# A change to a kernel

A Trainium2 kernel in raw Bass. Each change is traced through the code before it is run; then its result is given, and at the end why.

## The inputs

From the reference program:

~~~python
D_MODEL = 1024
BATCH = 1
SEQ = 256
DEPTH = 2
GRID_W = 64
ROPE_THETA = 10000.0
Q_BLOCK = 128
EPS = 1e-6
PLE_DIM = 256
MLA_HEADS = 8
MLA_Q_LORA = 256
MLA_KV_LORA = 128
MLA_NOPE = 64
MLA_ROPE = 32
MLA_V = 64
GLA_HEADS = 4
GLA_DK = 64
GLA_DV = 128
GLA_GATE_RANK = 16
GLA_GATE_NORM = 16.0
GLA_CHUNK = 64
GQA_HEADS = 16
GQA_KV_HEADS = 4
GQA_HEAD_DIM = 64
N_EXPERTS = 16
EC_CAPACITY_FACTOR = 2
EXPERT_FF = 1024
D_MIX = MLA_HEADS * MLA_V + GLA_HEADS * GLA_DV
EVEN_SPLITS = (MLA_Q_LORA, MLA_KV_LORA, MLA_ROPE,
               GLA_HEADS * GLA_DK, GLA_HEADS * GLA_DK, GLA_HEADS * GLA_DV,
               2 * GLA_GATE_RANK, GLA_HEADS * GLA_DV)
ODD_SPLITS = (GQA_HEADS * GQA_HEAD_DIM, GQA_KV_HEADS * GQA_HEAD_DIM, GQA_KV_HEADS * GQA_HEAD_DIM)
N_EVEN = (DEPTH + 1) // 2
N_ODD = DEPTH // 2
DEEPNORM_ALPHA = (2.0 * DEPTH) ** 0.25
DEEPNORM_BETA = (8.0 * DEPTH) ** -0.25
HEAD_DIM = 64
RET_HEADS = (3 * D_MODEL // 8) // HEAD_DIM
RET_CHUNK = 256
MOBA_TOPK = 3
def setup_inputs(seed=0):
    out = dict(first_inputs(seed))
    for name, value in second_inputs(seed + 1).items():
        if name != "x":
            out[name + "_2"] = value
    return out
def setup_inputs(seed=0):
    import zlib
    import numpy as np
    out = dict(_drawn_inputs(seed))
    spreads = {}
    factors = {'mla_q_norm': 8.0,
     'mla_kv_norm': 8.0,
     'gla_gate_w_fwd': 3.378,
     'gla_gate_b_fwd': 6.922,
     'gla_gate_w_bwd': 3.218,
     'gla_gate_b_bwd': 6.989,
     'gla_norm': 8.0,
     'gqa_q_norm': 8.0,
     'gqa_k_norm': 8.0,
     'ple_gate_b': 8.0,
     'ffn1_norm_2': 3.975,
     'conv_b_2': 2.946,
     'conv_ln_g_2': 28.35,
     'conv_ln_b_2': 26.001,
     'ffn2_norm_2': 5.069,
     'final_norm_2': 7.46,
     'mix_norm_2': 3.729}
    for name, (base, spread) in spreads.items():
        noise = np.random.default_rng([zlib.crc32(name.encode()), seed]).standard_normal(out[name].shape)
        drawn = base * np.exp(spread * noise) if base else spread * noise
        out[name] = __import__('jax').numpy.asarray(drawn.astype(out[name].dtype))
    for name, factor in factors.items():
        out[name] = (out[name] * factor).astype(out[name].dtype)
    return out
~~~

## The kernel

This version passes the check below. Parts that the changes do not touch are left out, as marked.

~~~python
import concourse.bass as bass
import concourse.mybir as mybir
import numpy as np
from concourse.alu_op_type import AluOpType as ALU
F32 = mybir.dt.float32
BF16 = mybir.dt.bfloat16
I32 = mybir.dt.int32
F32R = mybir.dt.float32r
ACT = mybir.ActivationFunctionType
AX = mybir.AxisListType.X
P = 128
SEQ = 256
TILES = SEQ // P
D = 1024
DC = D // P
DEPTH = 2
EPS = 1e-6
# ... lines 18 to 20 left out
MLA_HEADS, NOPE, V_DIM = 8, 64, 64
MLA_QK = NOPE + ROPE_A
GLA_HEADS, DK, DV, RANK, CHUNK = 4, 64, 128, 16, 64
N_CHUNKS = SEQ // CHUNK
GLA_WIDTH = GLA_HEADS * DK
GATE_NORM = 16.0
# ... lines 27 to 35 left out
GQA_HEADS, KV_HEADS, HD = 16, 4, 64
ODD_IN = (GQA_HEADS + 2 * KV_HEADS) * HD
# ... lines 38 to 46 left out
F_GROUPS = D_FF // FG
ROT_RET, ROT_MOBA = HD // 2, HD // 8
WEIGHT_SLOTS, SLOT = 6, 4096
def axial_tables(rot_dim):
    row = np.repeat(np.arange(SEQ // 64, dtype=np.float32), 64)
    col = np.tile(np.arange(64, dtype=np.float32), SEQ // 64)
    half = rot_dim // 2
    inv = (np.float32(10000.0) ** (-np.arange(0, half, 2, dtype=np.float32) / half)).astype(np.float32)
    ang = np.concatenate([row[:, None] * inv, col[:, None] * inv], axis=-1)
    return np.stack([np.cos(ang), np.sin(ang)], axis=1).astype(np.float32)
def shape_constants():
    m, l = np.arange(P)[:, None], np.arange(P)[None, :]
    same = (m // CHUNK) == (l // CHUNK)
    tri = np.stack([same & (m <= l), same & (m >= l), same & (m > l), same & (m < l)], axis=1)
    heads = np.arange(RET_HEADS, dtype=np.float32)
    log_gamma = np.log1p(-np.exp2(-5.0 - heads)).astype(np.float32)
    km, qc = np.arange(SEQ)[:, None], np.arange(SEQ)[None, :]
    rel = (qc - km).astype(np.float32)
    decay = np.where(rel >= 0, np.exp(log_gamma[:, None, None] * np.maximum(rel, 0.0)), 0.0) * HD ** -0.5
    ret_inv = np.float32(10000.0) ** (-np.linspace(0.0, 1.0, ROT_RET, dtype=np.float32))
    moba_inv = np.float32(500000.0) ** (-np.arange(ROT_MOBA, dtype=np.float32) / ROT_MOBA)
    f = np.float32
    return {
        "c_ident": np.eye(P, dtype=f),
# ... lines 71 to 73 left out
        "c_slots": np.arange(1, CAP + 1, dtype=f)[None, :],
        "c_causal": np.where(l <= m, 0.0, -1e30).astype(f),
        "c_decay": decay.astype(f).reshape(RET_HEADS, TILES, P, SEQ),
        "c_inv_freq": np.concatenate([ret_inv, moba_inv]).astype(f)[None, :],
        "c_group_mean": (((m // HD) == (l // HD)) / HD).astype(f),
    }
class Signal:
    def __init__(self, nc, name):
        self.sem = nc.alloc_semaphore(name)
        self.base = 0
    def at(self, n):
        return self.base + n
    def advance(self, n):
        self.base += n
class Chain:
    def __init__(self, nc, name):
        self.sem = nc.alloc_semaphore(name)
        self.steps = 0
    def link(self, engine, instruction):
        self.steps += 1
        instruction.then_inc(self.sem, 1)
        engine.wait_ge(self.sem, self.steps)
class WeightStream:
# ... lines 97 to 108 left out
    def take(self, n):
        self.taken += n
        return self.taken - n
    def slot(self, u):
        return self.ring[:, u % WEIGHT_SLOTS, :]
    def load(self, sp, u, index):
        for dst, src in self.units[u][0](self.slot(u), index):
            sp.dma_start(dst, src).then_inc(self.arrived[u % WEIGHT_SLOTS], 16)
    def issue(self, sp):
        for u in range(self.issued, min(self.taken + WEIGHT_SLOTS, len(self.units))):
            if u >= WEIGHT_SLOTS:
                sp.wait_ge(self.used, u - WEIGHT_SLOTS + 1)
            self.load(sp, u, self.units[u][1])
# ... lines 122 to 126 left out
def plan_weights(nc, stream, t):
    def matrix(w, n, leading=0):
        widths = [min(BANK, n - n0) for n0 in range(0, n, BANK)]
        for i, width in enumerate(widths):
            n0 = i * BANK - leading if i * BANK >= leading else n - leading + i * BANK
            def loads(slot, n0, width=width, w=w):
                rows = w.shape[0] // P
                dst = slot[:, 0:rows * width].rearrange("p (c n) -> p c n", c=rows)
                return [(dst, columns_of(w, n0, width))]
# ... lines 136 to 140 left out
    def ple_projection(slot, layer):
        return [(slot[:, 0:2 * D].rearrange("p (c n) -> p c n", c=2),
                 t["ple_w"][layer].rearrange("(c p) n -> p c n", p=P))]
    def experts(layer):
        def up_half(name, which):
            def loads(slot, e):
                w = t[name][layer, bass.ds(e, 1)].rearrange("e (p h c) f -> p (e h) (c f)", p=P, h=2)
                return [(slot, w[:, which, :])]
            return loads
        def down_half(which):
            def loads(slot, e):
                w = t["w2"][layer, bass.ds(e, 1)].rearrange("e (j p i) n -> p (e j) (i n)", p=P, i=2)
# ... lines 153 to 159 left out
    def ffn(which, layer):
        wg, wu, wd = (t[f"ffn{which}_{k}_2"] for k in ("wg", "wu", "wd"))
        def up(slot, f0):
            halves = slot.rearrange("p (h c f) -> p h c f", h=2, c=DC)
            return [(halves[:, h], w[layer, :, bass.ds(f0, FG)].rearrange("(c p) f -> p c f", p=P))
                    for h, w in enumerate((wg, wu))]
        def down(slot, f0):
            return [(slot[:, 0:2 * D].rearrange("p (c n) -> p c n", c=2),
                     wd[layer, bass.ds(f0, FG), :].rearrange("(c p) n -> p c n", p=P))]
# ... lines 169 to 171 left out
    for layer in range(DEPTH):
        if layer % 2 == 0:
# ... lines 174 to 177 left out
        matrix(t["w_o"][layer], D)
        matrix(t["ple_gate_w"][layer], D)
        stream.add(ple_projection, layer)
        experts(layer)
    for layer in range(DEPTH):
        ffn(1, layer)
        matrix(t["w_in_2"][layer], IN_2, 2 * CONV_W)
        matrix(t["w_out_2"][layer], D)
        ffn(2, layer)
def build_program(nc, t, out):
    address = {}
    def sb(name, *dims, dtype=F32):
        made = nc.alloc_sbuf_tensor(name, [P, *dims], dtype)
        address[name] = nc.sbuf_base - int(np.prod(dims)) * (2 if dtype == BF16 else 4)
        return made
    ring = sb("weight_ring", WEIGHT_SLOTS, SLOT)
    x = sb("x", TILES, D)
    x_cols = sb("x_cols", DC, SEQ)
    mix_cols = sb("mix_cols", DC, SEQ)
    assert address["mix_cols"] == address["x_cols"] + 4 * DC * SEQ
    ln_params = sb("ln_params", 2, D)
    ident = sb("ident", P)
    chunk_masks = sb("chunk_masks", 4, P)
# ... lines 201 to 206 stand in the diff
    routers = sb("routers", DEPTH, DC, EXPERTS)
    stat = sb("stat", 128)
    arena_size = 18552
    arena = sb("arena", arena_size)
    def over(name, below, word, *dims):
        return nc.alloc_sbuf_tensor_at(name, [P, *dims], F32R, offset=address[below] + 4 * word)
# ... lines 213 to 230 left out
    ps = nc.alloc_psum_tensor("psum", [P, 8, BANK], F32)
    signals = {}
    def signal(name):
        if name not in signals:
            signals[name] = Signal(nc, name)
        return signals[name]
    dve_chain, act_chain, pool_chain = (Chain(nc, n) for n in ("dve_chain", "act_chain", "pool_chain"))
# ... lines 238 to 243 left out
    class Arena:
        def __init__(self, at=0):
            self.at = at
        def take(self, *dims):
            n = int(np.prod(dims))
            assert self.at + n <= arena_size, (self.at, n)
            flat = arena[:, self.at:self.at + n]
            self.at += n
            if len(dims) == 1:
                return flat
            names = "abcd"[:len(dims)]
            spec = f"p ({' '.join(names)}) -> p {' '.join(names)}"
            return flat.rearrange(spec, **dict(zip(names[1:], dims[1:])))
    def load_params(sp, *pairs):
        for dst, src in pairs:
            sp.dma_start(dst, src, allow_slow_non_contiguous=True).then_inc(params.sem, 16)
            params_count[0] += 16
    def setup_ready(engine):
        engine.wait_ge(setup_loaded.sem, 32)
    def params_ready(engine):
        engine.wait_ge(params.sem, params_count[0])
    def spread(row):
        return row.partition_broadcast(P) if len(row.shape) == 1 else row.broadcast_to([P, row.shape[-1]])
    def setup(block):
        @block.sync
        def _(sp):
            sp.dma_start(ident[:, :], t["c_ident"]).then_inc(setup_loaded.sem, 16)
# ... lines 271 to 275 left out
    def load_constants(sp):
        load_params(
            sp,
            (chunk_masks[:, :, :], t["c_chunk_masks"]),
            (rope_mla[:, :, :, :], t["c_rope_mla"].rearrange("(a p) k f -> p a k f", p=P)),
            (rope_gqa[:, :, :, :], t["c_rope_gqa"].rearrange("(a p) k f -> p a k f", p=P)),
        )
# ... lines 283 to 288 stand in the diff
        for _ in range(n):
            pe.matmul(ps[:, SPARE_BANK, :], zeros_bf[:, 0:P], zeros_bf[:, :], start=True, stop=True)
    columns_made, gains_loaded = signal("columns_made"), signal("gains_loaded")
    x_written = signal("x_tiles_written")
    def column_steps(src, high, low, gain=None, root_diag=None, roots_ready=None, rows_ready=None, idle=(0, 0, 0)):
        turned, kept = signal("columns_turned"), signal("columns_high_kept")
        def place(c, a):
            return ps[:, c // 2, (c % 2) * SEQ + a * P:(c % 2) * SEQ + (a + 1) * P]
        def turn(pe):
# ... lines 298 to 301 left out
            if roots_ready is not None:
                pe.wait_ge(roots_ready.sem, roots_ready.at(1))
                for c in range(DC):
                    for a in range(TILES):
                        last = pe.matmul(place(c, a), src[:, a, c * P:(c + 1) * P], root_diag[:, a, :],
                                         start=True, stop=True)
                    if c % 2:
                        last.then_inc(turned.sem, 1)
                return
            for a in range(TILES):
# ... lines 312 to 315 left out
                for c in range(DC):
                    last = pe.transpose(place(c, a), src[:, a, c * P:(c + 1) * P], ident[:, :])
                    if c % 2 and a == TILES - 1:
                        last.then_inc(turned.sem, 1)
            idle_products(pe, idle[2])
        def keep_high(act):
            if gain is not None:
                act.wait_ge(gains_loaded.sem, gains_loaded.at(16))
            for b in range(DC // 2):
                act.wait_ge(turned.sem, turned.at(b + 1))
                if gain is None:
                    last = act.copy(high[:, 2 * b:2 * b + 2, :], ps[:, b, :].rearrange("p (c q) -> p c q", c=2))
                else:
                    for c in (2 * b, 2 * b + 1):
                        last = act.activation(high[:, c, :], ps[:, b, c % 2 * SEQ:c % 2 * SEQ + SEQ], ACT.Copy,
                                              scale=gain[:, c:c + 1])
# ... lines 332 to 346 left out
    def close_columns():
        signal("columns_turned").advance(DC // 2), signal("columns_high_kept").advance(DC // 2)
        columns_made.advance(DC // 2)
    def columns_ready(engine, banks=DC // 2):
        engine.wait_ge(columns_made.sem, columns_made.at(banks - DC // 2))
    def to_columns(block, src, high, low, first_high, load, first_low=None, rows_ready=None, cast_first=False,
                   idle=(0, 0, 0)):
        turn, keep_high, keep_low = column_steps(src, high, low, rows_ready=rows_ready, idle=idle)
        @block.sync
        def _(sp):
            load(sp)
# ... lines 358 to 373 left out
    class PartedProducts:
# ... lines 375 to 387 left out
        def part_high(self, act, i, half):
# ... lines 389 to 393 left out
            src = self.raw(i, half)
            act.copy(self.w_hi[:, half, 0:src.shape[-1]], src).then_inc(self.high.sem, 1)
        def part_low(self, dve, i, half):
            src = self.raw(i, half)
            dve.wait_ge(self.high.sem, self.high.at(2 * i + half + 1))
            dve.tensor_tensor(self.w_lo[:, half, 0:src.shape[-1]], src, self.w_hi[:, half, 0:src.shape[-1]].bitcast(F32),
# ... lines 400 to 402 left out
        def products(self, pe, i, only=None):
            width = self.width(i)
            for half in (range(2) if only is None else (only,)):
                high, low = (w[:, half, 0:DC // 2 * width].rearrange("p (c n) -> p c n", c=DC // 2) for w in
                             (self.w_hi, self.w_lo))
                for w_part, x_parts in ((high, (self.x_high, self.x_low)), (low, (self.x_high,))):
                    if w_part is high:
# ... lines 410 to 412 left out
                        elif i == 0:
                            columns_ready(pe, DC // 4 * (half + 1))
                    elif half == 0:
# ... lines 416 to 432 left out
        def wait(self, engine, i):
            engine.wait_ge(self.done.sem, self.done.at(2 * i + 2))
        def close(self):
            self.high.advance(2 * self.units), self.low.advance(self.units), self.done.advance(2 * self.units)
    def projection(n, banks=(4, 5, 6, 7, 0, 1, 2, 3)):
        return PartedProducts(stream.taken, n, x_hi, x_lo, banks, freed=signal("projection_kept"))
    def project(block, job, dst, leading=0, extra=None, activated=None, more_loads=None):
        n, units, banks, freed = job.n, job.units, job.banks, job.freed
        stream.take(units)
        extra, activated = extra or {}, activated or {}
        nothing = lambda engine, k: None
# ... lines 444 to 449 left out
        def _(pe):
            for k in range(2 * units):
                job.products(pe, k // 2, k % 2)
                extra.get("tensor", nothing)(pe, k)
        @block.scalar
        def _(act):
            def keep(i):
                job.wait(act, i)
                n0 = i * BANK - leading if i * BANK >= leading else n - leading + i * BANK
                for a in range(TILES):
                    bank = ps[:, banks[(TILES * i + a) % len(banks)], 0:job.width(i)]
                    split, function = activated.get(n0, (0, None))
                    if function is None:
                        last = act.copy(dst[:, a, n0:n0 + job.width(i)], bank)
                    else:
                        act.copy(dst[:, a, n0:n0 + split], bank[:, 0:split])
                        last = act.activation(dst[:, a, n0 + split:n0 + job.width(i)], bank[:, split:], function)
                    last.then_inc(freed.sem, 1)
            for k in range(2 * units):
# ... lines 469 to 472 left out
                extra.get("scalar", nothing)(act, k)
            keep(units - 1)
        @block.vector
        def _(dve):
            for k in range(2 * units):
                job.part_low(dve, k // 2, k % 2)
                extra.get("vector", nothing)(dve, k)
        if "gpsimd" in extra:
            @block.gpsimd
            def _(pool):
                extra["gpsimd"](pool)
# ... lines 484 to 489 left out
    def rotate(engine, first, second, cos, sin, scratch, chain=dve_chain):
# ... lines 491 to 499 left out
    def layer_norm_steps(dve, y, stats, wanted, got, offset, centred):
# ... lines 501 to 508 left out
        for a in range(TILES):
# ... lines 510 to 512 left out
            dve.tensor_tensor(x[:, a, :], y[:, a, :], ln_params[:, 1, :], ALU.add).then_inc(x_written.sem, 1)
# ... lines 514 to 519 left out
    def tile_ready(engine, a):
        engine.wait_ge(x_written.sem, x_written.at(a + 1 - TILES))
    def layer_norm_centre(act, y, stats, got, centred):
        act.wait_ge(got.sem, got.at(1))
        act.activation(y[:, 1, :], y[:, 1, :], ACT.Identity, scale=stats[:, 1, 14:15],
                       bias=stats[:, 1, 15:16]).then_inc(centred.sem, 1)
# ... lines 526 to 592 left out
    def attention(block, heads, q_of, k_of, v_of, mix_head, scale, masked, mem, beside=None, row_scale=None,
# ... lines 594 to 599 left out
        scores, norm, turned, kept, summed, stored = (signal(s) for s in (
# ... lines 601 to 613 left out
        def _(pe):
# ... lines 615 to 622 left out
            def turn(h):
# ... lines 624 to 630 left out
                last.then_inc(turned.sem, 1)
# ... lines 632 to 653 left out
        def _(dve):
            def peaks(h):
                dve.wait_ge(scores.sem, scores.at(h + 1))
                src = ps[:, bank(h), :].rearrange("p (a k) -> p a k", a=TILES)
                if masked:
                    if h >= deep:
                        dve.wait_ge(turned.sem, turned.at(h - deep + 1))
# ... lines 661 to 701 left out
        def _(act):
            def exps(h):
                act.wait_ge(peak.sem, peak.at(h + 1))
                if h >= deep:
                    act.wait_ge(turned.sem, turned.at(h - deep + 1))
                for a in range(TILES):
                    src = e_buf[:, h % deep, a, 0:keys(a)] if masked else ps[:, bank(h), a * SEQ:(a + 1) * SEQ]
                    act.activation(e_buf[:, h % deep, a, 0:keys(a)], src, ACT.Exp,
                                   bias=small[:, h % deep, a, 1:2],
                                   scale=scale if row_scale is None else row_scale(h)[:, a, :],
                                   accum_out=small[:, h % deep, a, 2:3]).then_inc(expd.sem, 1)
            def keep(h):
                act.wait_ge(turned.sem, turned.at(h + 1))
# ... lines 715 to 759 left out
    def latent_attention(h):
        base = TILES * EVEN_IN
        mem = Arena(base)
# ... lines 763 to 766 left out
        k_cols = mem.take(MLA_HEADS, SEQ)
# ... lines 768 to 780 left out
        squared, rooted, scaled, turned, taken, ready, kept, qk_made = (signal(s) for s in (
# ... lines 782 to 786 left out
        with nc.Block() as block:
# ... lines 788 to 797 left out
            def _(act):
# ... lines 799 to 806 left out
                for a in range(TILES):
                    act.activation(latent[:, a, 0:Q_LORA], h[:, a, O_CQ:O_CQ + Q_LORA], ACT.Copy,
                                   scale=roots[:, a:a + 1])
                    last = act.activation(latent[:, a, Q_LORA:], h[:, a, O_CKV:O_CKV + KV_LORA], ACT.Copy,
                                          scale=roots[:, 2 + a:3 + a])
                last.then_inc(scaled.sem, 1)
                params_ready(act)
                for c in range(3):
                    act.wait_ge(turned.sem, turned.at(c + 1))
                    last = act.activation(latent_cols[:, c, :], ps[:, c, 0:SEQ], ACT.Copy,
                                          scale=norm_cols[:, c:c + 1])
# ... lines 818 to 820 left out
                act.activation(soft, soft, ACT.Ln, bias=1.0).then_inc(soft_made.sem, 1)
# ... lines 822 to 834 left out
                for g in range(MLA_HEADS):
                    act.wait_ge(turned.sem, turned.at(3 + g + 1))
                    dst = (q_cols if g < 4 else k_cols)[0:MLA_QK, 2 * (g % 4):2 * (g % 4) + 2, :]
# ... lines 838 to 847 left out
            def _(pe):
# ... lines 849 to 853 left out
                for c in range(3):
# ... lines 855 to 857 left out
                    last.then_inc(turned.sem, 1)
# ... lines 859 to 882 left out
                for g in range(MLA_HEADS):
                    src = q if g < 4 else k
# ... lines 885 to 887 left out
                    last.then_inc(turned.sem, 1)
# ... lines 889 to 919 left out
        squared.advance(1), rooted.advance(1), scaled.advance(1), turned.advance(3 + MLA_HEADS)
        taken.advance(1), ready.advance(1), kept.advance(TILES), qk_made.advance(1)
        for s in (cleared, lr_turned, lr_kept, gate_logits, logits_taken, soft_made):
            s.advance(1)
        with nc.Block() as block:
            attention(block, MLA_HEADS, lambda i: q_cols[0:MLA_QK, i, :], lambda i: k_cols[0:MLA_QK, i, :],
                      lambda i, b: kv[:, b, i, NOPE:], 0, MLA_QK ** -0.5, False, Arena(mem_att))
        return base, log_a, gla_gain
    def gla(h, base, log_a, gain):
        mem = Arena(base)
# ... lines 930 to 941 left out
        turned, taken, cums, exps, scaled, tails = (signal(s) for s in (
            "columns_turned", "columns_taken", "decays_summed", "decay_factors", "columns_decayed",
            "decayed_keys"))
        silus, gains, ups, states, atts, masked, outs, squares, rooted, normed, mixed = (signal(s) for s in (
# ... lines 946 to 949 left out
        with nc.Block() as block:
# ... lines 951 to 954 left out
            def _(pe):
                for i, off in enumerate((O_GQ, O_GK)):
                    for pr in range(pairs):
                        for a in range(TILES):
                            last = pe.transpose(ps[:, 1 + i, pr * SEQ + a * P:pr * SEQ + (a + 1) * P],
                                                h[:, a, off + pr * P:off + (pr + 1) * P], ident[:, :])
                last.then_inc(turned.sem, 1)
                for d in range(2):
                    for pr in range(pairs):
                        for a in range(TILES):
                            last = pe.matmul(ps[:, 5 + d, pr * SEQ + a * P:pr * SEQ + (a + 1) * P],
                                             log_a[:, a, d * width + pr * P:d * width + (pr + 1) * P],
                                             chunk_masks[:, d, :], start=True, stop=True)
                    last.then_inc(cums.sem, 1)
                for a in range(TILES):
                    for d in range(2):
                        last = pe.matmul(ps[:, 7 * a, d * width:(d + 1) * width], chunk_masks[:, 2 + d, :],
# ... lines 972 to 1014 left out
                for c in range(GLA_HEADS):
                    for a in range(TILES):
                        last = pe.transpose(ps[:, c // 2, c % 2 * SEQ + a * P:c % 2 * SEQ + (a + 1) * P],
                                            o[:, a, c * P:(c + 1) * P], ident[:, :])
                last.then_inc(mixed.sem, 1)
            @block.scalar
            def _(act):
                act.activation(gate, h[:, :, O_GR:O_GR + GLA_HEADS * DV], ACT.Silu).then_inc(silus.sem, 1)
                act.wait_ge(turned.sem, turned.at(1))
                act.activation(qk_cols[:, 0], ps[:, 1, :].rearrange("p (c q) -> p c q", c=pairs), ACT.Copy,
                               scale=DK ** -0.5)
                act.copy(qk_cols[:, 1], ps[:, 2, :].rearrange("p (c q) -> p c q", c=pairs)).then_inc(taken.sem, 1)
                for d in range(2):
                    act.wait_ge(cums.sem, cums.at(d + 1))
                    cum = ps[:, 5 + d, :].rearrange("p (c q) -> p c q", c=pairs)
                    act.activation(up[:, d], cum, ACT.Exp, scale=1.0 / GATE_NORM)
                    act.activation(down[:, d], cum, ACT.Exp, scale=-1.0 / GATE_NORM).then_inc(exps.sem, 1)
                act.wait_ge(cums.sem, cums.at(3))
                for a in range(TILES):
                    last = act.activation(tail[:, a], ps[:, 7 * a, :].rearrange("p (d f) -> p d f", d=2), ACT.Exp,
                                          scale=1.0 / GATE_NORM)
                last.then_inc(exps.sem, 1)
                act.wait_ge(outs.sem, outs.at(1))
                for a in range(TILES):
                    for hd in range(GLA_HEADS):
                        last = act.activation(scrap, ps[:, 4 + 2 * a + hd % 2, hd // 2 * DV:hd // 2 * DV + DV],
                                              ACT.Square, accum_out=sums[:, GLA_HEADS * a + hd:GLA_HEADS * a + hd + 1])
                        act_chain.link(act, last)
                act.copy(sums[:, 0:1], sums[:, 0:1]).then_inc(squares.sem, 1)
                act.wait_ge(mixed.sem, mixed.at(1))
                for c in range(0, GLA_HEADS, 2):
                    act.copy(mix_cols[:, 4 + c:6 + c, :], ps[:, c // 2, :].rearrange("p (c q) -> p c q", c=2))
# ... lines 1047 to 1051 left out
            def _(dve):
                params_ready(dve)
# ... lines 1054 to 1069 left out
                for g in range(4):
                    dve.wait_ge(atts.sem, atts.at(g + 1))
                    mask = chunk_masks[:, g // 2:g // 2 + 1, :].broadcast_to([P, 4, P])
# ... lines 1073 to 1076 left out
                for step in range(N_CHUNKS - 1):
                    for d in range(2):
                        n = order[d][step]
                        nxt, end = (n + 1, (n + 1) * CHUNK - 1) if d == 0 else (n - 1, n * CHUNK)
                        for pr in range(pairs):
                            update = ps[:, 2 * d + pr + 4 * (n % 2), n // 2 * DV:n // 2 * DV + DV]
                            if step == 0:
# ... lines 1084 to 1088 left out
                    if step < N_CHUNKS - 2:
# ... lines 1090 to 1097 left out
                            scalar=roots[:, GLA_HEADS * a + hd:GLA_HEADS * a + hd + 1], in1=gate[:, a, cols],
                            op0=ALU.mult, op1=ALU.mult)
                last.then_inc(normed.sem, 1)
        scaled.advance(2), cums.advance(3), exps.advance(3)
        for s in (turned, taken, tails, silus, ups, states, outs, squares, rooted,
                  normed, mixed):
# ... lines 1104 to 1119 stand in the diff
            c2 = float(np.float32(np.round((two_pi - c1) * 2 ** 20) / 2 ** 20))
# ... lines 1121 to 1130 stand in the diff
            for c in (c1, c2, c3):
                dve_chain.link(dve, dve.scalar_tensor_tensor(out=angle, in0=turns, scalar=-c, in1=angle,
                                                             op0=ALU.mult, op1=ALU.add))
            dve.tensor_scalar(angle, angle, 3.1415925, -3.1415925, ALU.min, ALU.max).then_inc(self.reduced.sem, 1)
        def sines(self, act):
# ... lines 1136 to 1142 stand in the diff
        q_cols = mem.take(GQA_HEADS // 2, SEQ)
        k_cols = mem.take(KV_HEADS, SEQ)
        mem = Arena(MIX_LO_AT)
# ... lines 1146 to 1152 stand in the diff
        mem = Arena(PARTS_AT)
        k_twice = Arena(TILES * ODD_IN + half_heads // 2 * SEQ).take(TILES, KV_HEADS, 2, HD)
        job = projection(ODD_IN)
        kept = job.freed
# ... lines 1157 to 1166 stand in the diff
            "q_heads_rotated", "columns_turned", "q_columns_kept"))
        starts = [K0, 0, half_heads * HD]
        count = [KV_HEADS, half_heads, half_heads]
        def heads_of(g):
            return h[:, :, starts[g]:starts[g] + count[g] * HD].rearrange("p a (h d) -> p a h d", d=HD)
        def stat_of(g, base):
# ... lines 1173 to 1180 left out
        def sum_heads(dve, g):
            n = TILES * count[g]
            dve.wait_ge(squared.sem, squared.at(g + 1))
            dve.tensor_reduce(stat_of(g, 0), squares[:, 0:n * HD].rearrange("p (h d) -> p h d", d=HD), AX,
                              ALU.add).then_inc(summed.sem, 1)
        def root_heads(pool, g):
            pool.wait_ge(summed.sem, summed.at(g + 1))
            root, n = stat_of(g, 64), TILES * count[g]
            a, b = (1.0 / HD, EPS) if g == 0 else (1.0, HD * EPS)
# ... lines 1190 to 1196 stand in the diff
                    last = dve.tensor_tensor(rope_gained[:, which, i].rearrange("p (a f) -> p a f", a=TILES),
                                             rope_gqa[:, :, i // 2, :], gain.broadcast_to([P, TILES, HD // 2]), ALU.mult)
            last.then_inc(tables_gained.sem, 1)
        def rotate_heads(dve, g):
            heads, n = heads_of(g), count[g]
            dve.wait_ge(kept.sem, kept.at(TILES * (g + 1)))
            dve.wait_ge(tables_gained.sem, tables_gained.at(1))
# ... lines 1204 to 1215 left out
        def finish_keys(dve):
            dve_chain.link(dve, rotate_heads(dve, 0))
            dve.wait_ge(rooted.sem, rooted.at(1))
            root = stat_of(0, 64).rearrange("p (a h u) -> p a h u", a=TILES, u=1)
            for a in range(TILES):
                last = dve.tensor_tensor(k_twice[:, a], heads_of(0)[:, a].rearrange("p h (u d) -> p h u d", u=1)
                                         .broadcast_to([P, KV_HEADS, 2, HD]),
                                         root[:, a].rearrange("p h (u v) -> p h u v", u=1)
                                         .broadcast_to([P, KV_HEADS, 2, HD]), ALU.mult)
            last.then_inc(doubled.sem, 1)
        def turn_queries(pe, chunks, bank):
            for i, c in enumerate(chunks):
                for a in range(TILES):
                    last = pe.transpose(ps[:, bank, i * SEQ + a * P:i * SEQ + (a + 1) * P],
                                        h[:, a, c * P:(c + 1) * P], ident[:, :])
            last.then_inc(turned.sem, 1)
        def place_queries(act, chunk, bank, nth):
# ... lines 1233 to 1258 stand in the diff
        class Queries:
# ... lines 1260 to 1291 stand in the diff
                    place_queries(act, 6, 5, 6)
            @staticmethod
# ... lines 1294 to 1300 stand in the diff
                elif step == 13:
                    stored = signal("values_kept")
                    dve.wait_ge(stored.sem, stored.at(4))
                    part_mix(dve, 0)
            @staticmethod
            def gpsimd(pool):
# ... lines 1307 to 1313 left out
        def rotate_last(pool):
# ... lines 1315 to 1319 left out
            pool.wait_ge(rotated.sem, rotated.at(1))
# ... lines 1321 to 1325 left out
            pool.tensor_tensor(second, fs, sc, ALU.add).then_inc(rotated.sem, 1)
        def query_scale(i):
            g, n = 1 + i // half_heads, i % half_heads
            return stat_of(g, 64).rearrange("p (a h) -> p a h", a=TILES)[:, :, n:n + 1]
        group = GQA_HEADS // KV_HEADS
        half = lambda i: slice(i % 2 * HD, i % 2 * HD + HD)
        attention(block, GQA_HEADS, lambda i: q_cols[half(i), i // 2, :], lambda i: k_cols[half(i), i // group, :],
                  lambda i, b: h[:, b, V0 + i // group * HD:V0 + (i // group + 1) * HD], 0, None, False, mem,
# ... lines 1334 to 1340 stand in the diff
        spread_back = mem.take(EXPERTS, SEQ)
        assert mem.at == REST_AT
        rest = mem.take(TILES, D)
        tokens_now = mem.take(DC, CAP)
        back_now = mem.take(SEQ)
# ... lines 1346 to 1354 left out
        router = routers[:, layer]
# ... lines 1356 to 1363 left out
        bias = Arena(loop_end - D).take(D)
# ... lines 1365 to 1370 left out
        def router_high_part(act):
            act.wait_ge(routers_loaded.sem, 16 * DEPTH)
            act.wait_ge(mixed.sem, mixed.at(0))
            act.copy(router_hi[:, :, :], router).then_inc(router_high.sem, 1)
        def router_low(dve):
            dve.wait_ge(router_high.sem, router_high.at(1))
            dve.tensor_tensor(router_lo[:, :, :], router, router_hi[:, :, :].bitcast(F32),
# ... lines 1378 to 1383 stand in the diff
            tile_ready(sp, 1)
            load_params(sp, (ln_params[:, 0, :], spread(t["ln2_g"][layer])),
                        (ln_params[:, 1, :], spread(t["ln2_b"][layer])))
        to_columns(block, x, gate_hi, gate_lo, router_high_part, load, router_low, rows_ready=tile_ready,
                   cast_first=True, idle=(26, 6, 8))
        stream.take(2)
        ple_unit = stream.take(1)
        logits, affs, turned, ranked, turned_back, hot, gathered, kept, four, spread_s = (signal(s) for s in (
# ... lines 1392 to 1403 left out
        def _(pe):
# ... lines 1405 to 1413 left out
            for a in range(TILES):
                last = pe.transpose(ps[:, 3, a * EXPERTS:(a + 1) * EXPERTS], left[0:EXPERTS, a * P:(a + 1) * P],
                                    ident[0:EXPERTS, 0:EXPERTS])
            last.then_inc(logits.sem, 1)
            params_ready(pe)
            for c in range(2):
                for a in range(TILES):
                    last = pe.transpose(ps[:, 1, c * SEQ + a * P:c * SEQ + (a + 1) * P],
                                        p_tokens[:, a, c * P:(c + 1) * P], ident[:, :])
# ... lines 1423 to 1425 left out
            for a in range(TILES):
                last = pe.transpose(ps[0:EXPERTS, 2, a * P:(a + 1) * P], aff[:, a, :], ident[:, :])
            last.then_inc(turned.sem, 1)
# ... lines 1429 to 1431 left out
            for a in range(TILES):
                last = pe.transpose(ps[:, 3, a * EXPERTS:(a + 1) * EXPERTS], rank[0:EXPERTS, a * P:(a + 1) * P],
                                    ident[0:EXPERTS, 0:EXPERTS])
# ... lines 1435 to 1447 left out
            for g in range(EXPERTS // 2):
# ... lines 1449 to 1452 left out
                for i in range(2):
                    for a in range(TILES):
                        last = pe.transpose(ps[:, g % 4, i * SEQ + a * P:i * SEQ + (a + 1) * P],
                                            four_hot[a][:, 2 * g + i].rearrange("p j s -> p (j s)"), ident[:, :])
# ... lines 1457 to 1468 left out
        def _(act):
            act.copy(rows_hi[:, :, :], x[:, :, :]).then_inc(rows_high.sem, 1)
            act.wait_ge(maxed.sem, maxed.at(1))
            act.activation(aff, aff, ACT.Exp).then_inc(exped.sem, 1)
            act.wait_ge(ple_p.sem, ple_p.at(1))
            act.copy(p_cols, ps[:, 1, :].rearrange("p (c q) -> p c q", c=2)).then_inc(ple_pk.sem, 1)
            for half in range(2):
                job.part_high(act, 1, half)
            for c in range(DC):
                act.wait_ge(gathered.sem, gathered.at(c + 1))
                act.copy(picked_cols[:, c], ps[:, c % 4, :].rearrange("p (e s) -> p e s", e=EXPERTS)
                         ).then_inc(kept.sem, 1)
            for g in range(EXPERTS // 2):
                act.wait_ge(spread_s.sem, spread_s.at(g + 1))
                act.copy(spread_back[:, 2 * g:2 * g + 2, :], ps[:, g % 4, :].rearrange("p (e q) -> p e q", e=2)
# ... lines 1484 to 1490 left out
        def _(dve):
# ... lines 1492 to 1508 left out
            dve.wait_ge(turned.sem, turned.at(1))
# ... lines 1510 to 1521 left out
            params_ready(dve)
# ... lines 1523 to 1541 left out
            for h in range(2):
                for a in range(TILES):
                    cols = slice(h * BANK, (h + 1) * BANK)
                    dve.tensor_tensor(rest[:, a, cols], bias[:, cols], ps[:, 4 + 2 * h + a, :],
# ... lines 1546 to 1559 left out
        for s in (logits, affs, turned, ranked, turned_back, hot, exped, ple_p, ple_pk, logit_rows, logit_kept,
                  router_high, router_low_kept):
            s.advance(1)
        job.close()
        rows_high.advance(1), maxed.advance(1), ones_made.advance(1), four.advance(2)
        biased.advance(4), ple_s.advance(4), ple_v.advance(3), ple_added.advance(1)
        gathered.advance(DC), kept.advance(DC), spread_s.advance(EXPERTS // 2), spread_kept.advance(EXPERTS // 2)
# ... lines 1567 to 1627 left out
        def _(act):
            with act.Fori(0, EXPERTS) as e:
# ... lines 1630 to 1632 left out
                act.copy(hc, ps[:, 4, 0:2 * P].rearrange("p (i q) -> p i q", i=2)).then_inc(h_kept.sem, 1)
                act.wait_ge(used, e * 6 + (first + 6))
                act.copy(partial[:, 0:BANK], ps[:, 6, :]).then_inc(part_0.sem, 1)
# ... lines 1636 to 1695 left out
    def rms_columns(block, gain_row, diag_at, idle, more_high=None, more_params=()):
# ... lines 1697 to 1701 left out
        def _(sp):
            columns_ready(sp)
            sp.dma_start(norm_cols[:, :], gain_row.rearrange("(c p) -> p c", p=P),
                         allow_slow_non_contiguous=True).then_inc(gains_loaded.sem, 16)
# ... lines 1706 to 1733 left out
    def first_ffn_high(act):
        stream.wait(act, stream.taken)
        act.copy(up_hi[:, 0], ffn_up_weights(stream.taken)[:, :, :, 0:P]).then_inc(signal("up_high_kept").sem, 1)
    def ffn(block, gain_row, next_high, idle=20):
        mem = Arena(13312)
# ... lines 1739 to 1757 left out
        def arrived(engine, u, r):
            value = stream.value[u]
            step = stream.value[u + WEIGHT_SLOTS] - value if u + WEIGHT_SLOTS < first + 2 * F_GROUPS else 0
            engine.wait_ge(stream.arrived[u % WEIGHT_SLOTS], shifted(r, step, value))
# ... lines 1762 to 1764 left out
        def all_steps(engine, step, last, before_loop=None):
# ... lines 1766 to 1774 left out
        def _(sp):
            def reload(u, r):
                sp.wait_ge(used, r * WEIGHT_SLOTS + (u - WEIGHT_SLOTS + 1))
                for dst, src in stream.units[u][0](stream.slot(u), r * (WEIGHT_SLOTS // 2 * FG) + stream.units[u][1]):
                    sp.dma_start(dst, src).then_inc(stream.arrived[u % WEIGHT_SLOTS], 16)
# ... lines 1780 to 1786 left out
        def _(pe):
# ... lines 1788 to 1832 left out
            def step(k, r):
# ... lines 1834 to 1839 left out
        def _(act):
            def high_up(k, r):
# ... lines 1842 to 1845 left out
                act.copy(up_hi[:, k % 2], up_weights(k)).then_inc(hi_up.sem, 1)
            def high_down(k, r):
# ... lines 1848 to 1851 left out
                act.copy(down_hi[:, k % 2], down_weights(k)).then_inc(hi_down.sem, 1)
            def step(k, r):
# ... lines 1854 to 1864 left out
        def _(dve):
# ... lines 1866 to 1889 left out
            def step(k, r):
# ... lines 1891 to 1918 left out
    def second_mixer(block, layer):
        mem = Arena()
# ... lines 1921 to 1930 left out
        after = mem.at
# ... lines 1932 to 2001 left out
        def heads():
            turned, rotated_ret, rotated_moba = (signal(s) for s in (
# ... lines 2004 to 2006 left out
            with nc.Block() as block:
# ... lines 2008 to 2018 left out
                def _(act):
# ... lines 2020 to 2022 left out
                    act.activation(conv_root, ps[:, 7, :].rearrange("p (c q) -> p c q", c=2), ACT.Sqrt,
                                   bias=EPS).then_inc(rooted.sem, 1)
                    for g in range(n_chunks // 2):
                        act.wait_ge(turned.sem, turned.at(g + 1))
# ... lines 2027 to 2043 left out
                def _(pe):
# ... lines 2045 to 2049 left out
                    for g in range(n_chunks // 2):
# ... lines 2051 to 2059 left out
                        last.then_inc(turned.sem, 1)
# ... lines 2061 to 2074 left out
            class Retention:
# ... lines 2076 to 2138 left out
                def scalar(act, step):
                    if step == -1:
                        params_ready(act)
                        act.wait_ge(scaled.sem, scaled.at(1))
                        for c in range(2):
                            act.activation(mix_cols[:, 2 * rc + c, :], centred[:, c, :], ACT.Silu,
                                           scale=conv_norm[:, 0, c:c + 1], bias=conv_norm[:, 1, c:c + 1])
# ... lines 2146 to 2196 left out
    def final_norm(block):
# ... lines 2198 to 2215 left out
        def _(dve):
            params_ready(dve)
            dve.wait_ge(rooted.sem, rooted.at(1))
            for a in range(TILES):
                dve.scalar_tensor_tensor(out=normed[:, a, :], in0=x[:, a, :], scalar=roots[:, a:a + 1],
                                         in1=ln_params[:, 0, :], op0=ALU.mult, op1=ALU.mult).then_inc(done.sem, 1)
# ... lines 2222 to 2266 left out
~~~

## The check

Each version is built for the chip and then run in the instruction-level simulator with its race detector on. The run must end, and the outputs must be finite and agree with the reference within bounds. A version can fail by a data race, a semaphore race, a deadlock, NaN or inf, wrong values, a read of memory that it has not written, or a refusal by the build. The simulator fills memory that was never written with NaN and refuses most reads of bytes that still belong to an earlier tile.

## Change 1, to the kernel above

~~~diff
--- before.py
+++ after.py
@@ -201,6 +201,8 @@
     rope_mla = sb("rope_mla", TILES, 2, ROPE_A // 2)
     rope_gqa = sb("rope_gqa", TILES, 2, HD // 2)
     causal, group_mean = chunk_masks[:, 0, :], chunk_masks[:, 1, :]
+    gqa_gains, inverse_frequencies = chunk_masks[:, 2, :], chunk_masks[:, 3, 0:ROT_RET + ROT_MOBA]
+    pos_i = sb("positions", TILES, dtype=I32)
     zeros_bf = sb("zeros_bf", BANK, dtype=BF16)
     half_power = sb("half_power", 32)
     norm_cols = sb("norm_cols", DC)
@@ -283,6 +285,14 @@
         for layer in range(DEPTH):
             sp.dma_start(routers[:, layer], t["router_w"][layer].rearrange("(c p) e -> p c e", p=P)
                          ).then_inc(routers_loaded.sem, 16)
+    odd_loaded = signal("odd_constants_loaded")
+    def load_odd_constants(sp):
+        for dst, src in ((gqa_gains[:, 0:HD], spread(t["gqa_q_norm"][0])), (gqa_gains[:, HD:2 * HD], spread(t["gqa_k_norm"][0])),
+                         (pos_i[:, :], t["positions_2"][0].rearrange("(a p) -> p a", p=P)),
+                         (inverse_frequencies, spread(t["c_inv_freq"]))):
+            sp.dma_start(dst, src, allow_slow_non_contiguous=True).then_inc(odd_loaded.sem, 16)
+    def odd_constants_ready(engine):
+        engine.wait_ge(odd_loaded.sem, 64)
     zeros_made = signal("zeros_made")
     SPARE_BANK = 7
     def idle_products(pe, n):
@@ -1104,16 +1114,12 @@
             s.advance(1)
         atts.advance(4), masked.advance(4)
     rope_2 = sb("rope_2", TILES, 2, ROT_RET + ROT_MOBA)
-    pos_i = sb("positions", TILES, dtype=I32)
     class PositionTables:
         def __init__(self, mem):
             n = ROT_RET + ROT_MOBA
-            self.inv, self.pos_f = mem.take(n), mem.take(TILES)
+            self.pos_f = mem.take(TILES)
             self.angle, self.turns, self.absolute = (mem.take(TILES, n) for _ in range(3))
             self.reduced = signal("angles_reduced")
-        def load(self, sp):
-            load_params(sp, (pos_i[:, :], t["positions_2"][0].rearrange("(a p) -> p a", p=P)),
-                        (self.inv, spread(t["c_inv_freq"])))
         def reduce_angles(self, dve):
             two_pi = 2 * np.pi
             c1 = 6.28125
@@ -1121,10 +1127,10 @@
             c3 = float(np.float32(two_pi - c1 - c2))
             magic = 1.5 * 2 ** 23
             angle, turns, pos_f = self.angle, self.turns, self.pos_f
-            params_ready(dve)
+            odd_constants_ready(dve)
             dve_chain.link(dve, dve.tensor_copy(pos_f, pos_i[:, :]))
             for a in range(TILES):
-                last = dve.tensor_scalar(angle[:, a, :], self.inv, pos_f[:, a:a + 1], None, ALU.mult)
+                last = dve.tensor_scalar(angle[:, a, :], inverse_frequencies, pos_f[:, a:a + 1], None, ALU.mult)
             dve_chain.link(dve, last)
             dve_chain.link(dve, dve.tensor_scalar(turns, angle, 1.0 / two_pi, magic, ALU.mult, ALU.add))
             dve_chain.link(dve, dve.tensor_scalar(turns, turns, -magic, None, ALU.add))
@@ -1136,7 +1142,9 @@
             act.wait_ge(self.reduced.sem, self.reduced.at(1))
             act_chain.link(act, act.activation(self.absolute, self.angle, ACT.Abs))
             act.activation(rope_2[:, :, 1, :], self.angle, ACT.Sin)
-            act.activation(rope_2[:, :, 0, :], self.absolute, ACT.Sin, scale=-1.0, bias=float(np.pi / 2))
+            act_chain.link(act, act.activation(rope_2[:, :, 0, :], self.absolute, ACT.Sin, scale=-1.0,
+                                               bias=float(np.pi / 2)))
+            act.activation(self.absolute[:, 0, 0:1], self.absolute[:, 0, 0:1], ACT.Exp)
     def odd_mixer(block):
         mem = Arena()
         h = mem.take(TILES, ODD_IN)
@@ -1146,7 +1154,6 @@
         half_heads = GQA_HEADS // 2
         scratch = mem.take(4, TILES * half_heads * HD // 2)
         squares = mem.take(TILES * half_heads * HD)
-        gains = mem.take(2, HD)
         rope_gained = mem.take(2, 4, TILES * HD // 2)
         tables = PositionTables(mem)
         assert mem.at <= PARTS_AT
@@ -1157,10 +1164,8 @@
         K0, V0 = GQA_HEADS * HD, (GQA_HEADS + KV_HEADS) * HD
         def load(sp):
             tile_ready(sp, 1)
-            load_params(sp, (gains[:, 0, :], spread(t["gqa_q_norm"][0])), (gains[:, 1, :], spread(t["gqa_k_norm"][0])),
-                        (ln_params[:, 0, :], spread(t["ln1_g"][1])), (ln_params[:, 1, :], spread(t["ln1_b"][1])),
+            load_params(sp, (ln_params[:, 0, :], spread(t["ln1_g"][1])), (ln_params[:, 1, :], spread(t["ln1_b"][1])),
                         (causal, t["c_causal"]), (group_mean, t["c_group_mean"]))
-            tables.load(sp)
         to_columns(block, x, x_hi, x_lo, lambda act: None, load, rows_ready=tile_ready, idle=(34, 6, 0))
         tables_gained, squared, summed, rooted, doubled, rotated, turned, placed = (signal(s) for s in (
             "rope_tables_gained", "squares_made", "squares_summed", "root_ready", "k_heads_doubled",
@@ -1190,7 +1195,8 @@
             pool_chain.link(pool, pool.tensor_scalar(root, stat_of(g, 0), a, b, ALU.mult, ALU.add))
             pool.tensor_tensor(root, root, half_power[:, 0:n], ALU.pow).then_inc(rooted.sem, 1)
         def gain_tables(dve):
-            params_ready(dve)
+            odd_constants_ready(dve)
+            gains = gqa_gains.rearrange("p (k d) -> p k d", k=2)
             for which in range(2):
                 for i in range(4):
                     gain = gains[:, which:which + 1, i % 2 * HD // 2:(i % 2 + 1) * HD // 2]
@@ -1233,26 +1239,45 @@
             act.wait_ge(turned.sem, turned.at(nth))
             act.copy(q_cols[:, chunk:chunk + 2, :], ps[:, bank, :].rearrange("p (c q) -> p c q", c=2)
                      ).then_inc(placed.sem, 1)
+        def turn_keys(pe):
+            pe.wait_ge(doubled.sem, doubled.at(1))
+            for b in range(2):
+                for i in range(2):
+                    for a in range(TILES):
+                        last = pe.transpose(ps[:, 2 + b, i * SEQ + a * P:i * SEQ + (a + 1) * P],
+                                            k_twice[:, a, 2 * b + i].rearrange("p u d -> p (u d)"), ident[:, :])
+                last.then_inc(turned.sem, 1)
+        def place_keys(act):
+            for b in range(2):
+                act.wait_ge(turned.sem, turned.at(b + 1))
+                act.copy(k_cols[:, 2 * b:2 * b + 2, :], ps[:, 2 + b, :].rearrange("p (c q) -> p c q", c=2)
+                         ).then_inc(placed.sem, 1)
+        def heads_on_tensor(pe, k):
+            if k == 4:
+                turn_keys(pe)
         def heads_on_scalar(act, k):
             if k == 2:
                 tables.sines(act)
             if k in (3, 5):
                 square_heads(act, k // 2 - 1)
+            if k == 5:
+                place_keys(act)
         def heads_on_vector(dve, k):
-            if k == 0:
-                gain_tables(dve)
             if k == 1:
                 tables.reduce_angles(dve)
+            if k == 2:
+                gain_tables(dve)
+            if k == 3:
+                sum_heads(dve, 0)
             if k == 4:
-                sum_heads(dve, 0)
+                finish_keys(dve)
             if k == 5:
-                finish_keys(dve)
+                sum_heads(dve, 1)
                 rotate_heads(dve, 1).then_inc(rotated.sem, 1)
-                sum_heads(dve, 1)
         def heads_on_gpsimd(pool):
             root_heads(pool, 0), root_heads(pool, 1)
         project(block, job, h, leading=2 * KV_HEADS * HD,
-                extra={"scalar": heads_on_scalar, "vector": heads_on_vector, "gpsimd": heads_on_gpsimd})
+                extra={"tensor": heads_on_tensor, "scalar": heads_on_scalar, "vector": heads_on_vector, "gpsimd": heads_on_gpsimd})
         tables.reduced.advance(1)
         kept_before = kept.base - TILES * job.units
         mixed = signal("mix_parts_made")
@@ -1260,32 +1285,23 @@
             @staticmethod
             def tensor(pe, step):
                 if step == -1:
-                    pe.wait_ge(doubled.sem, doubled.at(1))
-                    for b in range(2):
-                        for i in range(2):
-                            for a in range(TILES):
-                                last = pe.transpose(ps[:, 2 + b, i * SEQ + a * P:i * SEQ + (a + 1) * P],
-                                                    k_twice[:, a, 2 * b + i].rearrange("p u d -> p (u d)"), ident[:, :])
-                        last.then_inc(turned.sem, 1)
                     pe.wait_ge(rotated.sem, rotated.at(1))
                     turn_queries(pe, (0, 1), 4)
                     turn_queries(pe, (2, 3), 5)
-                    pe.wait_ge(placed.sem, placed.at(2))
+                    pe.wait_ge(placed.sem, placed.at(4))
                 elif step == 3:
                     turned_kept = signal("turned_kept")
                     pe.wait_ge(rotated.sem, rotated.at(2))
                     pe.wait_ge(turned_kept.sem, turned_kept.at(4))
                     turn_queries(pe, (4, 5), 4)
                     turn_queries(pe, (6, 7), 5)
-                    pe.wait_ge(placed.sem, placed.at(4))
+                    pe.wait_ge(placed.sem, placed.at(6))
             @staticmethod
             def scalar(act, step):
                 if step == -1:
-                    for b in range(2):
-                        act.wait_ge(turned.sem, turned.at(b + 1))
-                        act.copy(k_cols[:, 2 * b:2 * b + 2, :], ps[:, 2 + b, :].rearrange("p (c q) -> p c q", c=2))
                     place_queries(act, 0, 4, 3)
                     place_queries(act, 2, 5, 4)
+                elif step == 1:
                     square_last(act)
                 elif step == 5:
                     place_queries(act, 4, 4, 5)
@@ -1294,7 +1310,7 @@
             def vector(dve, step):
                 if step == -1:
                     dve.wait_ge(rooted.sem, rooted.at(2))
-                elif step == 1:
+                elif step == 2:
                     sum_heads(dve, 2)
                 elif step == 7:
                     dve.wait_ge(rooted.sem, rooted.at(3))
@@ -1334,7 +1350,7 @@
                   beside=Queries, row_scale=query_scale, first_bank=2)
         for s in (squared, summed, rooted):
             s.advance(3)
-        tables_gained.advance(1), doubled.advance(1), rotated.advance(2), turned.advance(6), placed.advance(4)
+        tables_gained.advance(1), doubled.advance(1), rotated.advance(2), turned.advance(6), placed.advance(6)
     def experts(block, layer, job, next_high):
         mem = Arena()
         picked_cols = mem.take(DC, EXPERTS, CAP)
@@ -1378,6 +1394,8 @@
                               ALU.subtract).then_inc(router_low_kept.sem, 1)
         def load(sp):
             sp.wait_ge(mixed.sem, mixed.at(0))
+            if layer == 0:
+                load_odd_constants(sp)
             load_params(sp, (p_tokens, t["p"][layer, 0].rearrange("(a p) d -> p a d", p=P)),
                         (slots, spread(t["c_slots"])),
                         (bias, spread(t["ple_gate_b"][layer:layer + 1, :])))
~~~

### Trace

1. Hunks in order.
 - Names `gqa_gains` = `chunk_masks[:, 2, :]` and `inverse_frequencies` = `chunk_masks[:, 3, 0:40]`; `positions` is allocated earlier.
 - New semaphore `odd_constants_loaded`, four DMAs, wait at 64.
 - `PositionTables` loses `inv` and `load`; `reduce_angles` waits on the new semaphore.
 - `sines` links its last Sin and adds an in-place Exp on one column of `absolute`.
 - `odd_mixer` drops `gains` and its loads; `gain_tables` waits on the new semaphore.
 - Key transposes (banks 2, 3) and `k_cols` copies move into the projection; vector steps are reordered.
 - `placed` goes from 4 to 6 counts; `square_last` moves from step -1 to 1, `sum_heads(2)` from 1 to 2.
 - `experts(0)` issues the new loads.

2. Do the new DMAs overwrite masks still needed? The printed readers of masks 2 and 3 are the tail matmuls in `gla`, `chunk_masks[:, 2 + d, :]`. They feed `cums.at(3)` on ScalarE, and that block ends before `experts(0)`, whose `load` also begins with `sp.wait_ge(mixed.sem, mixed.at(0))`. DVE's masks are `g // 2`, so 0 and 1. The later `causal` and `group_mean` loads touch rows 0 and 1 only. These regions are disjoint.

3. Shapes and counts. Gains are 64 + 64 = 128 words, the full row. `c_inv_freq` is 32 + 8 = 40 columns, matching the slice. The view `p (k d)`, k=2, gives [128, 2, 64], as `mem.take(2, HD)` did. The DMAs give 4 × 16 = 64. The Trainium skill's DMA page warns that intermediate values on a shared semaphore prove nothing; here only the full total is awaited, so all four have landed. The SBUF total is practically unchanged because `positions` only moved.

4. Removed `params_ready(dve)` waits: what did they cover? They covered positions, frequencies and gains (now by 64), `rope_gqa` (an early load, covered by `params_ready(dve)` in `gla` and in `experts`), and the ln1, causal and group-mean loads of this same `load`. The last group's question is whether the layer norm that reads `ln_params` waits by itself. Lines 501 to 508 and 526 to 592 are left out, so this cannot be settled from the printed lines. `final_norm` does have its own `params_ready(dve)`. No printed line shows a failure.

5. Are banks 2 and 3 free at k=4? Column turning used banks 0 to 3. `products` for i=0 calls `columns_ready(pe, DC // 4 * (half + 1))`: 2, then 4, so by k=1 PE has seen all four banks made. Projection unit 0 uses banks 4, 5; unit 1 uses 6, 7; unit 2 uses 0, 1. The transposes between the halves of unit 2 hit neither of its open accumulation banks, so its written bits remain.

6. Deadlock in the projection, by hand.
 - k=1: DVE reduces the angles; k=2: ScalarE's `sines` waits `reduced.at(1)`, while DVE's k=2 needs high 3, and `extra` on ScalarE follows the four hidden lines that make the part. DVE then gains the tables.
 - k=3: ScalarE squares the keys (g = 3//2-1 = 0); DVE `sum_heads(0)` waits squared 1; the pool roots them.
 - k=4: DVE needs high 5, kept 2, rooted 1, and then raises `doubled`. None needs PE's k=4. PE waits doubled 1 and raises turned 1 and 2.
 - Could PE's k=4 low product need DVE's k=5 `part_low`, since `low` advances once per unit? Even so, that call opens DVE's k=5 and needs only high 6, made by ScalarE before its k=5 extras. `place_keys` comes after both.
 - k=5: ScalarE does `square_heads(1)` before `place_keys`, so DVE's wait for squared 2 is met whatever PE does.
 The cycle does not form.

7. Data of the moved steps. `sum_heads(1)` now precedes `rotate_heads(1)`, so raw queries are squared before the in-place rotation. `finish_keys` at k=4 has kept 2, its gained tables from k=2, and a sum from k=3. `rotate_heads(1)` waits kept 4.

8. Arena overlap: `h` is words 0–3071, `q_cols` 3072–5119, `k_cols` 5120–6143, `k_twice` 4096–5119. `k_twice` overlaps query chunks 4–7, but these are placed after turned 5 and 6, issued after the key transposes. `k_cols` is written earlier than before. Its printed neighbours do not overlap it; `MIX_LO_AT`, `PARTS_AT` and the places of `x_hi` and `x_lo` are left out. `k_twice` next to it was already written in this phase.

9. `turned` and `placed`. Keys give turned 1, 2 and placed 1, 2; chunks 0 and 2 take nth 3, 4 and placed 3, 4; the last two take 5, 6. PE waits at 4 and 6, and the close advances 6 and 6. Scores start at bank 2 after placed 4, hence after the key copies and, in ScalarE order, after `keep(2)`. Query transposes into banks 4 and 5 follow rotated 1, which implies kept 4.

10. Attention steps. ScalarE squares the last heads at step 1; DVE waits squared 3 at step 2, still a step later. Their exact place within a step is left out. PE's step 3 waits rotated 2 and turned_kept 4, both after ScalarE's step 1. The wait of `rotate_last` on the squares is in lines 1315–1319, left out; if it names squared 3, the source still lies before step 3.

11. The Exp: its input was read by the linked Sin, so write-after-read is closed by `act_chain`. The value is at most exp(3.15), finite. Nothing printed reads `absolute` again, and `tables` lies below `PARTS_AT`, where the attention memory starts.

12. Weighing. No printed line yields a failure. The riskiest new access is the early key transpose into banks 2 and 3, closed by `columns_ready(pe, DC // 4 * (half + 1))`. What remains is the dropped `params_ready(dve)` before `ln_params`, a possible data race that the printed lines do not establish. The forecast is a pass.

Verdict before the run: it passes the check (chance of passing: 75 in 100).

### Result

The version failed with a semaphore race.

~~~text
SemaphoreRace: SP (I-3146) increments semaphore 110:params_loaded from 336 to 352 and is not ordered after DVE (I-3107)'s wait for it >= 336, which can be met by SP (I-2078) (incremented it to 288), SP (I-2079) (incremented it to 304), SP (I-2080) (incremented it to 320), SP (I-2081) (incremented it to 336) and also by SP (I-2079) (incremented it to 304), SP (I-2080) (incremented it to 320), SP (I-2081) (incremented it to 336) and this update: on hardware the wait may pass after either.
~~~

## Trying a fix

SP's I-2078 to I-2081 raise `params_loaded` to 336: by their number, the four loads left in `odd_mixer`. I-3146 (336 to 352) is likely the `p_tokens` load of `experts(1)`; it follows only `mixed.at(0)`. DVE's I-3107 likely precedes the layer norm. Before the change, `reduce_angles` and `gain_tables` waited for that total on DVE ahead of the mix parts, so `mixed` carried the four completions to SP. Their waits now name `odd_constants_loaded`, so the new increment follows neither I-3107 nor all four counted increments; it could stand in for I-2078's. A repair can order it after those increments. `params_ready(sp)` directly before `load_params` does so at the issuer, for both layers, and keeps the new DVE waits. No other printed `load_params` call lost such an order.

~~~diff
--- before.py
+++ after.py
@@ -1397,4 +1397,5 @@
             if layer == 0:
                 load_odd_constants(sp)
+            params_ready(sp)
             load_params(sp, (p_tokens, t["p"][layer, 0].rearrange("(a p) d -> p a d", p=P)),
                         (slots, spread(t["c_slots"])),
~~~

When `load` of `experts(1)` is traced the count is 336, so SP waits until all four loads have landed and its next increment is ordered after them. That is enough even if it precedes I-3107. SP issued those loads earlier, so no cycle is expected; in layer 0 the wait names older loads. No count or space changes. A race hidden behind this one, in left-out lines, is the remaining risk; a pass is likely. Chance of passing: 86 in 100.

The patched version passed the check.

The run confirms that ordering SP's next load after the four arrivals removes the reported race; the patched version was not run on a chip. The patch cures the fault. Layer 0 waits too, which no run showed to be needed. The cause's "waited for that total" is wrong: eight DMAs stood there, so the total was 400. The place of I-3107 was a guess at left-out lines. That of I-3146 is borne out by the printed count, since 336 to 352 is the next step after the four loads and the `p_tokens` load is the first to follow them. That the signal `mixed` follows DVE's `part_mix` is inferred from the names, because its body is left out.

## Why change 1 failed

The rule: an increment that a wait did not count is safe when it is ordered after that wait, or after the increments that the wait counted. It comes from how a wait for at least a count works: any increment may fill it.

Before the change, DVE waited for all of the odd mixer's loads before its `part_mix` signals, and `sp.wait_ge(mixed.sem, mixed.at(0))` carried that to SP. Afterwards `mixed` says nothing of those loads.

A chip is exposed too. The Trainium skill's DMA page says that DMAs in flight on one semaphore can fill each other's count, so DVE could read stale `ln_params`. With a whole attention in between this is improbable, and it was not run.

The trace in hindsight. Step 4 went wrong. It asked of the removed `params_ready(dve)` only which data it covered, and left "whether the layer norm that reads `ln_params` waits by itself" open as a possible data race. A later DVE wait evidently exists, and it is the one that fails. The step never asked what the early wait did for the semaphore. Step 12 repeated the omission: it named only a data race as the remaining risk.

`load_params` adds every DMA to one `params.sem`, and `params_ready` waits for the running total. Tracing how SP learns that the four DMAs landed would have led back to the two deleted DVE waits.

Step 3 applied the shared-semaphore warning to `odd_constants_loaded` alone, where it closes, and not to `params_loaded`. Step 10 asserted that `turned_kept` 4 comes after ScalarE's step 1, which the printed lines do not show. The patched version keeps the layout of the moved code, so the remaining closures fit its pass.

To carry over. When a change moves some loads to a new semaphore and drops waits on a shared running-total one, list the DMAs left on the old semaphore. Then check that the next increment of it is still ordered after their arrival or after every wait for the earlier total, as well as that each reader's data has landed.
